# Expert loop: a Pool-to-Vector hand-off around the early row gathers and the second block's weight split

A Trainium2 kernel in raw Bass, reviewed for correctness before it was run.

## The reference

~~~python
import math
import jax
import jax.numpy as jnp
from jax import lax
import numpy as np
D_MODEL = 1024
BATCH = 1
SEQ = 1024
DEPTH = 2
N_MIXERS = 2
N_SWA_LAYERS = (DEPTH + 1) // 2
N_DIFF_LAYERS = DEPTH // 2
HEAD_DIM = 64
QBLK = 128
SWA_HEADS = D_MODEL // HEAD_DIM
SWA_KV_HEADS = SWA_HEADS // 4
SWA_GROUP = SWA_HEADS // SWA_KV_HEADS
WINDOW = 128
KBLK = QBLK + 2 * WINDOW
SWA_QKV_WIDTH = (SWA_HEADS + 2 * SWA_KV_HEADS) * HEAD_DIM
DIFF_HEADS = D_MODEL // (2 * HEAD_DIM)
DIFF_VDIM = 2 * HEAD_DIM
DIFF_QKV_WIDTH = 2 * DIFF_HEADS * HEAD_DIM * 2 + DIFF_HEADS * DIFF_VDIM
N_GROUPS = 4
EXPERTS_PER_GROUP = 8
N_EXPERTS = N_GROUPS * EXPERTS_PER_GROUP
TOP_K = 2
D_EXPERT = D_MODEL // 2
MOE_BLK = 128
NORM_EPS = 1e-6
SUBLN_EPS = 1e-5
kernel_name = "hybrid_swa_diffattn_hmoe_encoder"
def rmsnorm(x, g, eps=NORM_EPS):
    xf = x.astype(jnp.float32)
    y = xf * lax.rsqrt(jnp.mean(xf * xf, axis=-1, keepdims=True) + eps)
    return y.astype(x.dtype) * g
def alibi_slopes(n_heads):
    h = jnp.arange(1, n_heads + 1, dtype=jnp.float32)
    return jnp.exp2(-8.0 * h / n_heads)
def lambda_init_fn(layer_idx):
    return 0.8 - 0.6 * math.exp(-0.3 * layer_idx)
def windowed_gqa_attention(h, w_qkv, w_o, sink):
    b, s, _ = h.shape
    nb = s // QBLK
    qkv = h @ w_qkv
    q = qkv[..., :SWA_HEADS * HEAD_DIM]
    k = qkv[..., SWA_HEADS * HEAD_DIM:(SWA_HEADS + SWA_KV_HEADS) * HEAD_DIM]
    v = qkv[..., (SWA_HEADS + SWA_KV_HEADS) * HEAD_DIM:]
    q = q.reshape(b, s, SWA_KV_HEADS, SWA_GROUP, HEAD_DIM) * (HEAD_DIM ** -0.5)
    k = k.reshape(b, s, SWA_KV_HEADS, HEAD_DIM)
    v = v.reshape(b, s, SWA_KV_HEADS, HEAD_DIM)
    pad = ((0, 0), (WINDOW, WINDOW), (0, 0), (0, 0))
    kp = jnp.pad(k, pad)
    vp = jnp.pad(v, pad)
    qb = q.reshape(b, nb, QBLK, SWA_KV_HEADS, SWA_GROUP, HEAD_DIM).transpose(1, 0, 2, 3, 4, 5)
    slopes = alibi_slopes(SWA_HEADS).reshape(SWA_KV_HEADS, SWA_GROUP)[:, :, None, None]
    sink_l = sink.astype(jnp.float32).reshape(SWA_KV_HEADS, SWA_GROUP)[:, :, None, None]
    def block(args):
        qi, i = args
        start = i * QBLK
        kb = lax.dynamic_slice_in_dim(kp, start, KBLK, axis=1)
        vb = lax.dynamic_slice_in_dim(vp, start, KBLK, axis=1)
        qpos = start + jnp.arange(QBLK)
        kpos = start - WINDOW + jnp.arange(KBLK)
        dist = jnp.abs(qpos[:, None] - kpos[None, :])
        valid = (kpos[None, :] >= 0) & (kpos[None, :] < s) & (dist <= WINDOW)
        logits = jnp.einsum('bqkgd,bskd->bkgqs', qi, kb).astype(jnp.float32)
        logits = logits - slopes * dist.astype(jnp.float32)
        logits = jnp.where(valid, logits, -jnp.inf)
        m = jnp.maximum(jnp.max(logits, axis=-1, keepdims=True), sink_l)
        p = jnp.exp(logits - m)
        denom = jnp.sum(p, axis=-1, keepdims=True) + jnp.exp(sink_l - m)
        probs = (p / denom).astype(vb.dtype)
        return jnp.einsum('bkgqs,bskd->bqkgd', probs, vb)
    out = lax.map(block, (qb, jnp.arange(nb)))
    out = out.transpose(1, 0, 2, 3, 4, 5).reshape(b, s, SWA_HEADS * HEAD_DIM)
    return out @ w_o
def differential_attention(h, w_qkv, w_o, lam, subln_g, lambda_init):
    b, s, _ = h.shape
    nb = s // QBLK
    qk_w = 2 * DIFF_HEADS * HEAD_DIM
    qkv = h @ w_qkv
    q = qkv[..., :qk_w].reshape(b, s, DIFF_HEADS, 2, HEAD_DIM) * (HEAD_DIM ** -0.5)
    k = qkv[..., qk_w:2 * qk_w].reshape(b, s, DIFF_HEADS, 2, HEAD_DIM)
    v = qkv[..., 2 * qk_w:].reshape(b, s, DIFF_HEADS, DIFF_VDIM)
    lamf = lam.astype(jnp.float32)
    lam_full = (jnp.exp(jnp.sum(lamf[0] * lamf[1])) - jnp.exp(jnp.sum(lamf[2] * lamf[3]))
                + lambda_init)
    slopes = alibi_slopes(DIFF_HEADS)[None, :, None, None, None]
    kpos = jnp.arange(s)
    qb = q.reshape(b, nb, QBLK, DIFF_HEADS, 2, HEAD_DIM).transpose(1, 0, 2, 3, 4, 5)
    def block(args):
        qi, i = args
        qpos = i * QBLK + jnp.arange(QBLK)
        dist = jnp.abs(qpos[:, None] - kpos[None, :]).astype(jnp.float32)
        logits = jnp.einsum('bqhcd,bshcd->bhcqs', qi, k).astype(jnp.float32) - slopes * dist
        a = jax.nn.softmax(logits, axis=-1)
        wmap = a[:, :, 0] - lam_full * a[:, :, 1]
        return jnp.einsum('bhqs,bshe->bqhe', wmap.astype(v.dtype), v)
    o = lax.map(block, (qb, jnp.arange(nb)))
    o = o.transpose(1, 0, 2, 3, 4).reshape(b, s, DIFF_HEADS, DIFF_VDIM)
    o = rmsnorm(o, subln_g, eps=SUBLN_EPS) * (1.0 - lambda_init)
    return o.reshape(b, s, DIFF_HEADS * DIFF_VDIM) @ w_o
def hierarchical_moe(h, w_group, b_group, w_router, b_router, w_gate, w_up, w_down):
    b, s, d = h.shape
    x2 = h.reshape(b * s, d)
    n = x2.shape[0]
    lg = (x2 @ w_group + b_group).astype(jnp.float32)
    pg_all = jax.nn.softmax(lg, axis=-1)
    g = jnp.argmax(lg, axis=-1)
    pg = jnp.take_along_axis(pg_all, g[:, None], axis=1)[:, 0]
    le = (x2 @ w_router + b_router).astype(jnp.float32).reshape(n, N_GROUPS, EXPERTS_PER_GROUP)
    le = jnp.take_along_axis(le, g[:, None, None], axis=1)[:, 0]
    pe = jax.nn.softmax(le, axis=-1)
    top_p, top_i = lax.top_k(pe, TOP_K)
    top_p = top_p / jnp.sum(top_p, axis=-1, keepdims=True)
    weights = pg[:, None] * top_p
    eid = g[:, None] * EXPERTS_PER_GROUP + top_i
    flat_e = eid.reshape(-1)
    flat_w = weights.reshape(-1)
    flat_t = jnp.arange(n * TOP_K) // TOP_K
    order = jnp.argsort(flat_e)
    se, st, sw = flat_e[order], flat_t[order], flat_w[order]
    counts = jnp.zeros((N_EXPERTS,), jnp.int32).at[flat_e].add(1)
    padded = ((counts + MOE_BLK - 1) // MOE_BLK) * MOE_BLK
    start = jnp.cumsum(counts) - counts
    pend = jnp.cumsum(padded)
    pstart = pend - padded
    dest = pstart[se] + (jnp.arange(n * TOP_K) - start[se])
    cap = n * TOP_K + N_EXPERTS * MOE_BLK
    n_blocks = cap // MOE_BLK
    slot_tok = jnp.zeros((cap,), jnp.int32).at[dest].set(st)
    slot_w = jnp.zeros((cap,), x2.dtype).at[dest].set(sw.astype(x2.dtype))
    block_e = jnp.minimum(jnp.searchsorted(pend, jnp.arange(n_blocks) * MOE_BLK, side='right'),
                          N_EXPERTS - 1)
    xs = x2[slot_tok].reshape(n_blocks, MOE_BLK, d)
    def expert_block(args):
        xb, e = args
        hid = jax.nn.silu(xb @ w_gate[e]) * (xb @ w_up[e])
        return hid @ w_down[e]
    ys = lax.map(expert_block, (xs, block_e)).reshape(cap, d)
    out = jnp.zeros_like(x2).at[slot_tok].add(ys * slot_w[:, None])
    return out.reshape(b, s, d)
def setup_inputs(seed: int = 0) -> dict:
    key = jax.random.key(seed)
    ks = jax.random.split(key, 20)
    f32 = jnp.float32
    nrm = lambda k, shape, scale: jax.random.normal(k, shape, f32) * scale
    return {
        "x": jax.random.normal(ks[0], (BATCH, SEQ, D_MODEL), f32),
        "norm_mix": 1.0 + nrm(ks[1], (DEPTH, D_MODEL), 0.02),
        "norm_ffn": 1.0 + nrm(ks[2], (DEPTH, D_MODEL), 0.02),
        "swa_w_qkv": nrm(ks[3], (N_SWA_LAYERS, D_MODEL, SWA_QKV_WIDTH), D_MODEL ** -0.5),
        "swa_w_o": nrm(ks[4], (N_SWA_LAYERS, SWA_HEADS * HEAD_DIM, D_MODEL), (SWA_HEADS * HEAD_DIM) ** -0.5),
        "swa_sink": nrm(ks[5], (N_SWA_LAYERS, SWA_HEADS), 0.5),
        "diff_w_qkv": nrm(ks[6], (N_DIFF_LAYERS, D_MODEL, DIFF_QKV_WIDTH), D_MODEL ** -0.5),
        "diff_w_o": nrm(ks[7], (N_DIFF_LAYERS, DIFF_HEADS * DIFF_VDIM, D_MODEL), (DIFF_HEADS * DIFF_VDIM) ** -0.5),
        "diff_lambda": nrm(ks[8], (N_DIFF_LAYERS, 4, HEAD_DIM), 0.1),
        "diff_subln": 1.0 + nrm(ks[9], (N_DIFF_LAYERS, DIFF_VDIM), 0.02),
        "moe_w_group": nrm(ks[10], (DEPTH, D_MODEL, N_GROUPS), D_MODEL ** -0.5),
        "moe_b_group": nrm(ks[11], (DEPTH, N_GROUPS), 0.01),
        "moe_w_router": nrm(ks[12], (DEPTH, D_MODEL, N_EXPERTS), D_MODEL ** -0.5),
        "moe_b_router": nrm(ks[13], (DEPTH, N_EXPERTS), 0.01),
        "moe_w_gate": nrm(ks[14], (DEPTH, N_EXPERTS, D_MODEL, D_EXPERT), D_MODEL ** -0.5),
        "moe_w_up": nrm(ks[15], (DEPTH, N_EXPERTS, D_MODEL, D_EXPERT), D_MODEL ** -0.5),
        "moe_w_down": nrm(ks[16], (DEPTH, N_EXPERTS, D_EXPERT, D_MODEL), D_EXPERT ** -0.5),
        "final_norm": 1.0 + nrm(ks[17], (D_MODEL,), 0.02),
    }
def reference(x, norm_mix, norm_ffn, swa_w_qkv, swa_w_o, swa_sink, diff_w_qkv, diff_w_o,
              diff_lambda, diff_subln, moe_w_group, moe_b_group, moe_w_router, moe_b_router,
              moe_w_gate, moe_w_up, moe_w_down, final_norm):
    for i in range(DEPTH):
        hn = rmsnorm(x, norm_mix[i])
        j = i // N_MIXERS
        if i % N_MIXERS == 0:
            x = x + windowed_gqa_attention(hn, swa_w_qkv[j], swa_w_o[j], swa_sink[j])
        else:
            x = x + differential_attention(hn, diff_w_qkv[j], diff_w_o[j], diff_lambda[j],
                                           diff_subln[j], lambda_init_fn(i))
        x = x + hierarchical_moe(rmsnorm(x, norm_ffn[i]), moe_w_group[i], moe_b_group[i],
                                 moe_w_router[i], moe_b_router[i], moe_w_gate[i],
                                 moe_w_up[i], moe_w_down[i])
    return rmsnorm(x, final_norm)
_drawn_inputs = setup_inputs
def setup_inputs(seed=0):
    import zlib
    import numpy as np
    out = dict(_drawn_inputs(seed))
    spreads = {}
    factors = {}
    for name, (base, spread) in spreads.items():
        noise = np.random.default_rng([zlib.crc32(name.encode()), seed]).standard_normal(out[name].shape)
        drawn = base * np.exp(spread * noise) if base else spread * noise
        out[name] = jnp.asarray(drawn.astype(out[name].dtype))
    for name, factor in factors.items():
        out[name] = (out[name] * factor).astype(out[name].dtype)
    return out
~~~

## The kernel before

This version passed the check below.

Parts that the change does not touch are left out, as marked.

~~~python
import math
from contextlib import ExitStack
import concourse.bass as bass
from concourse import mybir
F32 = mybir.dt.float32
F32R = mybir.dt.float32r
I32 = mybir.dt.int32
ALU = mybir.AluOpType
ACT = mybir.ActivationFunctionType
AX = mybir.AxisListType.X
P = 128
T = 1024
D = 1024
NT = T // P
KD = D // P
HALF = 512
HEAD = 64
Q_SCALE = HEAD ** -0.5
NORM_EPS = 1e-6
SUBLN_EPS = 1e-5
MASKED = -1e30
HALVES = (slice(0, 64), slice(64, 128))
GROUPS = 4
PER_GROUP = 8
EXPERTS = GROUPS * PER_GROUP
HIDDEN = 512
KH = HIDDEN // P
TOP_K = 2
CAP = 96
SPARE = T * TOP_K // CAP
ROWS = EXPERTS + SPARE
COLS = ROWS + 2
EXTRA = 24
STEPS = T // CAP
PIECE = KD * HIDDEN // 2
EARLY = 4
# ... lines 37 to 43 left out
def wait_count(eng, sem, count):
    if not (isinstance(count, int) and count == 0):
        eng.wait_ge(sem, count)
def wait_apart(eng, sem, count, passed):
    eng.wait_ge(sem, count)
    eng.sem_inc(passed, 1)
class Trunk:
    def __init__(self, nc, stack):
        self.nc, self.stack, self.used = nc, stack, []
    def sem(self, name):
        handle = self.nc.alloc_semaphore(name=name)
        self.used.append(handle)
        return handle
    def lasting_sem(self, name):
        return self.nc.alloc_semaphore(name=name)
    def clear_semaphores(self):
        numbers = sorted(h.num for h in self.used)
        spans = []
        for n in numbers:
            if spans and spans[-1][1] == n:
                spans[-1][1] = n + 1
            else:
# ... lines 66 to 71 left out
        for h in self.used:
            self.nc.release_semaphore(h)
        self.used = []
def setup(t):
    nc = t.nc
    keep = t.stack.enter_context
    t.x = keep(nc.sbuf_tensor("x_res", [P, NT, D], F32))
    t.ident = keep(nc.sbuf_tensor("ident", [P, P], F32))
    t.zero_col = keep(nc.sbuf_tensor("zero_col", [P, 1], F32))
    t.eps_col = keep(nc.sbuf_tensor("eps_col", [P, 1], F32))
    t.weight = keep(nc.sbuf_tensor("choice_weight", [P, 2, NT], F32))
# ... lines 83 to 85 left out
    t.out_slot = keep(nc.sbuf_tensor("choice_slot", [P, 2 * NT], I32))
    t.shared = keep(nc.sbuf_tensor("shared", [P, 3 * 4 * 3 * P], F32))
# ... lines 88 to 100 left out
class Router:
    def __init__(self, t, keep):
        sb = lambda what, *shape: keep(t.nc.sbuf_tensor(f"router_{what}", [P, *shape], F32))
# ... lines 104 to 114 left out
class Gain:
    def __init__(self, t, keep):
        self.b, self.loaded = keep(t.nc.sbuf_tensor("gain_b", [P, D], F32)), t.lasting_sem("gain_loaded")
# ... lines 118 to 166 left out
class Norm:
# ... lines 168 to 206 left out
    def scalar(self, act, meanwhile=()):
        for tt in range(NT + 2):
# ... lines 209 to 219 left out
            if tt >= 2:
                done = tt - 2
                act.wait_ge(self.turned, done + 1)
                if self.tiles_T and done >= self.tiles_T:
                    act.wait_ge(self.used, done - self.tiles_T + 1)
                act.copy(self.tile_T(done) if self.tiles_T else self.hi[:, :, done * P:(done + 1) * P],
                         self.turned_tile(done)).then_inc(self.copied, 1)
    def vector(self, dve, meanwhile=(), second=None):
# ... lines 228 to 230 left out
        for tt in range(NT):
# ... lines 232 to 247 left out
            else:
                dve.scalar_tensor_tensor(
# ... lines 250 to 252 left out
                   .then_inc(self.hn_ready, 1)
            if not self.tiles_T and tt >= 2:
                self.low_part(dve, tt - 2)
            if 0 < tt - NT // 2 <= len(meanwhile):
# ... lines 257 to 273 left out
class Projections:
    COLS = 3 * P
# ... lines 276 to 282 left out
    def load(self, sp, step):
        raw = self.first_raw if isinstance(step, int) and step == 0 else self.raw
        at = 0
        for column, n in self.columns(step):
# ... lines 287 to 293 left out
    def high_part(self, act, step, j):
        first = isinstance(step, int) and step == 0
        if j == 0:
            act.wait_ge(self.loaded, 48 * step + 48)
# ... lines 298 to 301 left out
    def low_part(self, dve, step, j):
        first = isinstance(step, int) and step == 0
        dve.wait_ge(self.hi_done, 3 * step + j + 1)
        raw, cols = self.first_raw if first else self.raw, slice(j * P, (j + 1) * P)
        dve.tensor_tensor(self.lo[:, :, cols], raw[:, :, cols], self.hi[:, :, cols].bitcast(F32), ALU.subtract)\
           .then_inc(self.lo_done, 1)
    def tensor(self, pe, out, step, o, first, ks=range(KD)):
        j, n = self.order[o]
        if first and o == 0:
            for tt in range(NT - 2):
                self.norm.turn(pe, tt)
        if first and o == 1:
            self.norm.turn(pe, NT - 2)
            self.norm.turn(pe, NT - 1)
        if first and (o == 0 or (n == 1 and self.order[o - 1][1] == 0 and o < 4)):
            pe.wait_ge(self.norm.banks_read, (n + 1) * NT // 2)
        if n == 0 and 0 in ks:
            pe.wait_ge(self.lo_done, 3 * step + j + 1)
        cols, rows = slice(j * P, (j + 1) * P), slice(n * HALF, (n + 1) * HALF)
# ... lines 321 to 325 left out
class OutProjection:
# ... lines 327 to 356 left out
    def tensor(self, pe, tt):
        pe.wait_ge(self.o_lo_done, 2 * tt + 2)
        for k in range(KD):
# ... lines 360 to 362 left out
            for n in range(2):
                if k == 0 and tt >= 2:
                    pe.wait_ge(self.added, 2 * (tt - 2) + n + 1)
                cols = slice(n * HALF, (n + 1) * HALF)
# ... lines 367 to 377 left out
def windowed_attention(t, gain, w_qkv, w_o, sink, x_rows, args):
    nc = t.nc
    KV = 4
    QH = 4
    NQ = KV * QH
    WIN = 3 * P
# ... lines 384 to 386 left out
    TILES = sum(tiles)
    with ExitStack() as ctx:
        sb = lambda *a: ctx.enter_context(nc.sbuf_tensor(*a))
        S = ctx.enter_context(nc.psum_tensor("a0_S", [P, 4, HALF], F32))
        TO = ctx.enter_context(nc.psum_tensor("a0_TO", [P, 4, HALF], F32))
        TB, O = TO[:, 0:2, :], TO[:, 2:4, :]
# ... lines 393 to 427 left out
        with nc.Block() as block:
# ... lines 429 to 451 left out
            def _(act):
                norm.scalar(act, [lambda j=j: projections.high_part(act, 0, j) for j in range(3)])
                def group(g, last_group):
# ... lines 455 to 468 left out
                    for o in range(6):
# ... lines 470 to 478 left out
                        else:
                            for there in HALVES:
                                act.copy(k_hi[there, cols], out[0:64])
                            act.copy(kvT[:, cols], out).then_inc(hi_ready, 1)
                        if n == 1 and j < 2 and not last_group:
                            projections.high_part(act, g + 1, j)
                        if o in (3, 4):
                            exponentials(o - 3)
                    for i in range(NT):
# ... lines 488 to 494 left out
                        if i >= 1:
                            turned_out(i)
                        if i == 3 and not last_group:
                            projections.high_part(act, g + 1, 2)
                with act.Fori(0, KV - 1) as g:
# ... lines 500 to 509 left out
            def _(dve):
# ... lines 511 to 522 left out
                OWN = 4 + 5 * NT
# ... lines 524 to 531 left out
                def group(g, last_group):
# ... lines 533 to 596 left out
                    for i in range(2, NT):
# ... lines 598 to 600 left out
                        heads_out(i - 1)
                        if i in (2, 4) and not last_group:
                            projections.low_part(dve, g + 1, i // 2)
                    if last_group:
# ... lines 605 to 619 left out
            def _(pe):
                AHEAD, REST = {6: range(0, 2), 7: range(2, 3)}, range(3, KD)
                def group(g, first_group, last_group):
# ... lines 623 to 642 left out
                    def product(i):
# ... lines 644 to 660 left out
                        turn(1)
                        if i in AHEAD and not last_group:
                            projections.tensor(pe, projected(0), g + 1, 0, False, AHEAD[i])
                        if i >= 2:
# ... lines 665 to 670 left out
                    for o in range(6):
                        (j, n), out = projections.order[o], projected(o)
                        if o == 0 and not first_group:
                            projections.tensor(pe, out, g, o, False, REST)
                            continue
# ... lines 676 to 701 left out
def route(t, name, layer, moe):
    nc = t.nc
    NL = GROUPS + EXPERTS
    PAD = EXPERTS // 2
    PARTS = ((0, NT // 2), (NT // 2, NT))
    with ExitStack() as ctx:
        sb = lambda *a: ctx.enter_context(nc.sbuf_tensor(*a))
        ps = lambda *a: ctx.enter_context(nc.psum_tensor(*a))
# ... lines 710 to 744 left out
        diff, ex = v("diff", NT), moe.second_part
        pick = v("pick", 2, NT * EXPERTS)
        place, extra0, more = moe.place, v("extra0", 2 * NT), v("more", 2 * NT)
        over = v("over", EXPERTS * STEPS)
# ... lines 749 to 764 left out
        with nc.Block(no_gpsimd_drain=True) as block:
# ... lines 766 to 874 left out
            def _(dve):
# ... lines 876 to 948 left out
                own(ts_(expert[:, :], code[:, :, :].rearrange("p a b -> p (a b)"), -1.0, 64.0, ALU.mult, ALU.add))
                by_expert = pick[:, :, :].rearrange("p c (a b) -> p (c a) b", b=EXPERTS)
                over_slots = lambda a, n: a.unsqueeze(2).broadcast_to((P, 2 * NT, n))
                own(tt_(token_hot[:, :, :], hot[:, :, :].rearrange("p c (a b) -> p (c a) b", b=EXPERTS),
                        over_slots(token[:, :], EXPERTS), ALU.mult))
                dve.wait_ge(counted, 2)
                own(tt_(pick[:, :, :], hot[:, :, :], C_ps[:, 0:NT * EXPERTS].unsqueeze(1).broadcast_to((P, 2, NT * EXPERTS)), ALU.mult))
                own(red(place[:, :], by_expert, AX, ALU.add))
                def place_hots(c):
# ... lines 958 to 1003 left out
def differential_attention(t, w_qkv, w_o, lambda_init, x_rows, args):
    nc = t.nc
    HEADS = 8
    VD = 2 * HEAD
    QK = HEADS * 2 * HEAD
    SPAN = 2 * T - P
    with ExitStack() as ctx:
        sb = lambda *a: ctx.enter_context(nc.sbuf_tensor(*a))
        S = ctx.enter_context(nc.psum_tensor("a1_S", [P, 4, HALF], F32))
        TO = ctx.enter_context(nc.psum_tensor("a1_TO", [P, 4, HALF], F32))
        TB, O = TO[:, 0:2, :], TO[:, 2:4, :]
# ... lines 1015 to 1050 left out
        with nc.Block() as block:
# ... lines 1052 to 1071 left out
            def _(act):
# ... lines 1073 to 1078 left out
                def head(h, last_head):
# ... lines 1080 to 1093 left out
                    for o in range(6):
# ... lines 1095 to 1106 left out
                        else:
                            act.copy(vT[:, cols], out).then_inc(vT_ready, 1)
                            act.wait_ge(v_turned, 2 * h + n + 1)
                            act.copy(v_rows[:, 4 * n:4 * n + 4, :], TB[:, n, :].rearrange("p (a b) -> p a b", b=VD))\
                               .then_inc(v_rows_ready, 1)
                        if n == 1 and j < 2 and not last_head:
                            projections.high_part(act, h + 1, j)
                        if o == 4:
                            exponentials(0)
                    for i in range(NT):
# ... lines 1117 to 1123 left out
                        for b in range(2):
                            act.wait_ge(m_turned, 2 * n + b + 1)
                            act.copy(mixT[:, i % 2, b * HALF:(b + 1) * HALF], TB[:, b, :]).then_inc(mixT_ready, 1)
                        if i == 3 and not last_head:
                            projections.high_part(act, h + 1, 2)
                        if i >= 3:
# ... lines 1130 to 1145 left out
            def _(dve):
# ... lines 1147 to 1163 left out
                OWN = 2 * NT + 1
                def head(h, last_head):
# ... lines 1166 to 1195 left out
                    for o in range(6):
# ... lines 1197 to 1209 left out
                        if j < 2:
                            last.then_inc(parts_ready, 1)
                        if n == 1 and j < 2 and not last_head:
                            projections.low_part(dve, h + 1, j)
                        if o == 4:
                            biased_scores(0)
                            mix(0)
                    for i in range(NT):
# ... lines 1218 to 1221 left out
                        if i > 0:
                            mix(i)
                        if i == 4 and not last_head:
                            projections.low_part(dve, h + 1, 2)
                    head_out(NT - 2)
# ... lines 1227 to 1255 left out
            def _(pe):
                REST = range(4, KD)
                def head(h, first_head, last_head):
# ... lines 1259 to 1304 left out
                    for o in range(6):
                        (j, n), out = projections.order[o], projected(o)
                        if o == 4:
                            pe.wait_ge(parts_ready, 4 * h + 1)
                        projections.tensor(pe, out, h, o, first_head, REST if o == 0 and not first_head else range(KD))
                        if o == 4:
                            pe.wait_ge(parts_ready, 4 * h + 4)
# ... lines 1312 to 1336 left out
def final_norm(t, out):
    nc = t.nc
    BUFS = 8
    with ExitStack() as ctx:
        sb = lambda *a: ctx.enter_context(nc.sbuf_tensor(*a))
# ... lines 1342 to 1382 left out
class Experts:
    def __init__(self, t, name, w_gate, w_up, w_down, dram, ctx):
        nc = t.nc
        sb = lambda *a: ctx.enter_context(nc.sbuf_tensor(*a))
        self.t, self.name = t, name
        self.weights = (w_gate, w_up, w_down)
        self.hn_rows, self.out_rows = dram
        self.raw = [sb(f"{name}_raw_gate", [P, KD * HIDDEN], F32), t.shared[:, 0:KD * HIDDEN],
                    sb(f"{name}_raw_down", [P, KD * HIDDEN], F32)]
        self.table = sb(f"{name}_table", [CAP, EXPERTS + EXTRA], I32)
        self.control = sb(f"{name}_control", [1, COLS + 1], I32)
        self.xg = sb(f"{name}_xg", [CAP, D], F32)
        s = lambda what: t.sem(f"{name}_{what}")
        self.gathered = t.lasting_sem(f"{name}_gathered")
        names = ("gate", "up", "down")
        self.raw_loaded = [[s(f"{w}_loaded_{piece}") for piece in range(2)] for w in names]
        self.hi_done, self.lo_done = ([s(f"{w}_{n}") for w in names] for n in ("hi_done", "lo_done"))
        self.hi, self.lo = ([sb(f"{name}_{n}_{w}", [P, KD * HIDDEN], F32R) for w in names[:2]] for n in ("hi", "lo"))
        in_lo = lambda a, n: self.lo[1][:, a:a + 2 * NT * n].rearrange("p (c n) -> p c n", n=n)
        self.place_hot, self.token_hot = in_lo(0, CAP), in_lo(2 * NT * CAP, EXPERTS)
        self.place, self.row, self.token, self.slot_of_row = (
            sb(f"{name}_{what}", [P, 2 * NT], F32) for what in ("place", "row", "token", "slot_of_row"))
        self.count_up = sb(f"{name}_count_up", [P, CAP], F32)
        self.spare_ps = ctx.enter_context(nc.psum_tensor(f"{name}_spare", [P, HALF], F32))
        self.group_parts = sb(f"{name}_group_parts", [P, NT, GROUPS], F32)
        self.group_share, self.second_part, self.first_share = (
            sb(f"{name}_{what}", [P, NT], F32) for what in ("group_share", "second_part", "first_share"))
    def load(self, sp, w, piece, expert, to=None):
        to = w if to is None else to
        k = KH if w == 2 else KD
        cut = slice(piece * PIECE, (piece + 1) * PIECE)
        rows = self.weights[w][expert].rearrange("(p k) n -> p (k n)", k=k) if isinstance(expert, int) else \
            self.weights[w][bass.ds(expert, 1)].rearrange("e (p k) n -> p (e k n)", k=k)
        sp.dma_start(self.raw[to][:, cut], rows[:, cut]).then_inc(self.raw_loaded[to][piece], 16)
    def high_part(self, act, w, piece):
        cut = slice(piece * PIECE, (piece + 1) * PIECE)
        act.copy(self.hi[w][:, cut], self.raw[w][:, cut]).then_inc(self.hi_done[w], 1)
    def low_part(self, eng, w, b, piece):
        eng.wait_ge(self.hi_done[w], 2 * b + piece + 1)
        cut = slice(piece * PIECE, (piece + 1) * PIECE)
        eng.tensor_tensor(self.lo[w][:, cut], self.raw[w][:, cut], self.hi[w][:, cut].bitcast(F32), ALU.subtract)\
           .then_inc(self.lo_done[w], 1)
    def gather(self, pool, rows):
        pool.indirect_dma_start(out=self.xg[:, :], out_offset=None, in_=self.hn_rows,
                                in_offset=bass.IndirectOffsetOnAxis(rows, 0)).then_inc(self.gathered, 16)
    def run(self, load_next):
        t, nc, name = self.t, self.t.nc, self.name
        with ExitStack() as ctx:
            sb = lambda *a: ctx.enter_context(nc.sbuf_tensor(*a))
            ps = lambda *a: ctx.enter_context(nc.psum_tensor(*a))
            self.hi.append(sb(f"{name}_hi_down", [P, KH * D], F32R))
            self.lo.append(sb(f"{name}_lo_down", [P, KH * D], F32R))
            hi, lo, lo_done = self.hi, self.lo, self.lo_done
            in_down = lambda a, n: lo[2][:, a:a + 2 * NT * n].rearrange("p (c n) -> p c n", n=n)
            extra_place_hot, extra_token_hot = in_down(0, CAP), in_down(2 * NT * CAP, EXTRA)
            extra_row_hot = in_down(2 * NT * (CAP + EXTRA), EXTRA)
            pick, xg, gathered = sb(f"{name}_pick", [CAP, 1], I32), self.xg, self.gathered
            x_hi, x_lo = sb(f"{name}_x_hi", [P, KD * CAP], F32R), sb(f"{name}_x_lo", [P, KD * CAP], F32R)
            gated = sb(f"{name}_gated", [CAP, HIDDEN], F32)
            hid = sb(f"{name}_hid", [CAP, HIDDEN], F32)
            h_hi, h_lo = sb(f"{name}_h_hi", [P, KH * CAP], F32R), sb(f"{name}_h_lo", [P, KH * CAP], F32R)
            y = sb(f"{name}_y", [CAP, D], F32)
            G, U, HT = ps(f"{name}_G", [P, HALF], F32), ps(f"{name}_U", [P, HALF], F32), ps(f"{name}_HT", [P, HALF], F32)
            Y, XT = ps(f"{name}_Y", [P, 2, HALF], F32), ps(f"{name}_XT", [P, 2, HALF], F32)
            s = lambda what: t.sem(f"{name}_{what}")
            gate_done, up_done, down_done = s("gate_done"), s("up_done"), s("down_done")
            picked, x_turned, x_hi_done, x_lo_done = s("picked"), s("x_turned"), s("x_hi"), s("x_lo")
            gated_done, hid_done, h_turned, h_hi_done, h_lo_done = s("gated"), s("hid"), s("h_turned"), s("h_hi"), s("h_lo")
            pick_seen = s("pick_seen")
            extra_hot, extra_listed, extra_tabled, extra_ready, weighed = s("extra_hot"), s("extra_listed"), s("extra_tabled"), s("extra_ready"), s("weighed")
            extra_ps = self.spare_ps[0:CAP, 0:EXTRA]
            y_copied, y_stored = s("y_copied"), t.lasting_sem(f"{name}_y_stored")
            def steady_blocks(eng):
                return eng.value_load(self.control[0:1, 0:1], min_val=EXPERTS - 3, max_val=ROWS - 3)
            def in_turn(eng, step):
                last = steady_blocks(eng) + 2
                step(0, True, False)
                step(1, False, False)
                with eng.Fori(2, last) as b:
                    step(b, False, False)
                step(last, False, True)
                return last
            with nc.Block(no_gpsimd_drain=True) as block:
                @block.sync
                def _(sp):
                    def load(w, piece, b, expert):
                        sp.wait_ge(lo_done[w], 2 * b + piece - 1)
                        self.load(sp, w, piece, expert)
                    def expert_of(b):
                        return sp.value_load(self.control[0:1, bass.ds(b + 1, 1)], min_val=0, max_val=EXPERTS - 1)
                    last = steady_blocks(sp) + 2
                    for w in range(2):
                        for piece in range(2):
                            load(w, piece, 1, 1)
                    second = expert_of(2)
                    for w in range(2):
                        for piece in range(2):
                            load(w, piece, 2, second)
                    for piece in range(2):
                        load(2, piece, 1, 1)
                    with sp.Fori(2, last) as b:
                        following, expert = expert_of(b + 1), expert_of(b)
                        for w in range(2):
                            for piece in range(2):
                                load(w, piece, b + 1, following)
                        for piece in range(2):
                            load(2, piece, b, expert)
                    expert = expert_of(last)
                    for piece in range(2):
                        sp.wait_ge(lo_done[0], 2 * last + 1 + piece)
                        self.load(sp, 2, piece, expert, 0)
                    load_next(sp)
                @block.gpsimd
                def _(pool):
                    def gather_first(b):
                        pool.wait_ge(x_turned, 2 * b)
                        self.gather(pool, self.table[:, b:b + 1])
                    def gather(b):
                        pool.wait_ge(gathered, 16 * b)
                        pool.tensor_copy(pick[:, :], self.table[:, b:b + 1] if isinstance(b, int) else self.table[:, bass.ds(b, 1)])\
                            .then_inc(picked, 1)
                        pool.wait_ge(x_turned, 2 * b)
                        wait_apart(pool, picked, b - 3, pick_seen)
                        self.gather(pool, pick[:, :])
                    def store(b):
                        pool.wait_ge(y_copied, b + 1)
                        rows = self.out_rows.rearrange("(r c) n -> r c n", c=CAP)
                        pool.dma_start(rows[b] if isinstance(b, int) else rows[bass.ds(b, 1)].rearrange("r c n -> (r c) n"),
                                       y[:, :]).then_inc(y_stored, 16)
                    last = steady_blocks(pool) + 2
                    for b in range(1, 4):
                        gather_first(b)
                    store(0)
                    pool.wait_ge(extra_ready, 1)
                    with pool.Fori(2, last - 1) as b:
                        gather(b + 2)
                        store(b - 1)
                    for b in (last - 2, last - 1, last):
                        store(b)
                    wait_apart(pool, y_stored, 16 * (last + 1), pick_seen)
                    for m in range(EARLY):
                        gather_back(t, pool, m, t.first_back[m], t.first_gathered[m])
                def times(pe, out, left, right, K, N, piece):
                    (l_hi, l_lo), (r_hi, r_lo) = left, right
                    for k in range(piece * K // 2, (piece + 1) * K // 2):
                        rows = slice(k * CAP, (k + 1) * CAP)
                        for n in range(N // HALF):
                            cols = slice(k * N + n * HALF, k * N + (n + 1) * HALF)
                            pe.matmul(out[n], l_hi[:, rows], r_hi[:, cols], start=(k == 0), stop=False)
                            pe.matmul(out[n], l_lo[:, rows], r_hi[:, cols], start=False, stop=False)
                            last = pe.matmul(out[n], l_hi[:, rows], r_lo[:, cols], start=False, stop=(k == K - 1))
                    return last
                @block.tensor
                def _(pe):
                    def turn_x(b):
                        pe.wait_ge(gathered, 16 * (b + 1))
                        wait_count(pe, x_lo_done, 2 * b)
                        for half in range(2):
                            for k in range(4):
                                kk = 4 * half + k
                                last = pe.transpose(XT[:, half, k * CAP:(k + 1) * CAP], xg[:, kk * P:(kk + 1) * P],
                                                    t.ident[0:CAP, 0:CAP])
                            last.then_inc(x_turned, 1)
                    def turn_h(b):
                        pe.wait_ge(hid_done, b + 1)
                        wait_count(pe, h_lo_done, b)
                        for k in range(KH):
                            last = pe.transpose(HT[:, k * CAP:(k + 1) * CAP], hid[:, k * P:(k + 1) * P],
                                                t.ident[0:CAP, 0:CAP])
                        last.then_inc(h_turned, 1)
                    def down(b, last=False):
                        w = 0 if last else 2
                        pe.wait_ge(h_lo_done, b + 1)
                        wait_count(pe, y_copied, b)
                        for piece in range(2):
                            pe.wait_ge(lo_done[w], 2 * b + piece + (3 if last else 1))
                            times(pe, (Y[0:CAP, 0, :], Y[0:CAP, 1, :]), (h_hi, h_lo), (hi[w], lo[w]), KH, D, piece)\
                                .then_inc(down_done, 1)
                    def step(b, first, last):
                        if not first:
                            pe.wait_ge(gated_done, b)
                        for piece in range(2):
                            pe.wait_ge(x_lo_done, 2 * b + piece + 1)
                            pe.wait_ge(lo_done[0], 2 * b + piece + 1)
                            times(pe, (G[0:CAP, :],), (x_hi, x_lo), (hi[0], lo[0]), KD, HIDDEN, piece).then_inc(gate_done, 1)
                        if not first:
                            turn_h(b - 1)
                            pe.wait_ge(hid_done, b)
                        for piece in range(2):
                            pe.wait_ge(lo_done[1], 2 * b + piece + 1)
                            times(pe, (U[0:CAP, :],), (x_hi, x_lo), (hi[1], lo[1]), KD, HIDDEN, piece).then_inc(up_done, 1)
                        if not last:
                            turn_x(b + 1)
                        if first:
                            extra_table()
                        else:
# ... lines 1579 to 1613 left out
                        if not first:
                            h_part(b - 1)
                            split(0, b + 1, 0)
                        split(0, b + 1, 1)
                        if not last:
                            split(1, b + 1, 0)
                            x_part(b + 1)
                            split(1, b + 1, 1)
                        if not (first or last):
                            split(2, b, 0)
                        if not first:
                            y_part(b - 1)
                        if not (first or last):
                            split(2, b, 1)
                    x_part(0)
                    split(2, 0, 0, True)
                    split(2, 0, 1, True)
                    last = in_turn(act, step)
                    h_part(last)
                    y_part(last)
                @block.vector
                def _(dve):
                    def x_part(b):
                        for half in range(2):
                            dve.wait_ge(x_hi_done, 2 * b + half + 1)
                            cut = slice(half * 4 * CAP, (half + 1) * 4 * CAP)
                            dve.tensor_tensor(x_lo[:, cut], XT[:, half, 0:4 * CAP], x_hi[:, cut].bitcast(F32), ALU.subtract)\
                               .then_inc(x_lo_done, 1)
                    def h_part(b):
                        dve.wait_ge(h_hi_done, b + 1)
                        dve.tensor_tensor(h_lo[:, :], HT[:, 0:KH * CAP], h_hi[:, :].bitcast(F32), ALU.subtract)\
                           .then_inc(h_lo_done, 1)
                    def gate_times_up(b):
                        dve.wait_ge(gated_done, b + 1)
                        dve.wait_ge(up_done, 2 * b + 2)
                        dve.tensor_tensor(hid[:, :].rearrange("q (k p) -> q p k", k=KH), gated[:, :]
                                          .rearrange("q (p k) -> q p k", k=KH), U[0:CAP, :]
                                          .rearrange("q (p k) -> q p k", k=KH), ALU.mult).then_inc(hid_done, 1)
                    def first_step():
                        for piece in range(2):
                            self.low_part(dve, 0, 1, piece)
                        x_part(1)
                        gate_times_up(0)
                        for piece in range(2):
                            self.low_part(dve, 1, 1, piece)
                        dve.wait_ge(extra_tabled, 1)
                        dve.tensor_copy(self.table[:, EXPERTS:], extra_ps).then_inc(extra_ready, 1)
                        for piece in range(2):
                            self.low_part(dve, 2, 0, piece)
                    def choice_weights():
                        own = Step(dve, weighed)
                        own(dve.tensor_reduce(self.group_share[:, :], self.group_parts[:, :, :], AX, ALU.add))
                        own(dve.reciprocal(self.group_share[:, :], self.group_share[:, :]))
                        own(dve.tensor_scalar(self.first_share[:, :], self.second_part[:, :], 1.0, None, ALU.add))
                        own(dve.reciprocal(self.first_share[:, :], self.first_share[:, :]))
                        own(dve.tensor_tensor(t.weight[:, 0, :], self.group_share[:, :], self.first_share[:, :], ALU.mult))
                        dve.tensor_tensor(t.weight[:, 1, :], t.weight[:, 0, :], self.second_part[:, :], ALU.mult)
                    def step(b, first, last):
                        if first:
                            first_step()
                            return
                        h_part(b - 1)
                        self.low_part(dve, 0, b + 1, 0)
                        self.low_part(dve, 0, b + 1, 1)
                        if not last:
                            self.low_part(dve, 1, b + 1, 0)
                            x_part(b + 1)
                            self.low_part(dve, 1, b + 1, 1)
                        gate_times_up(b)
                        if not last:
                            self.low_part(dve, 2, b, 0)
                            self.low_part(dve, 2, b, 1)
                        if isinstance(b, int) and b == 1:
                            choice_weights()
                    def extra_hots():
                        own = Step(dve, extra_listed)
                        over_slots = lambda a, n: a.unsqueeze(2).broadcast_to((P, 2 * NT, n))
                        own(dve.tensor_tensor(extra_row_hot, over_slots(self.row[:, :], EXTRA),
                                              self.count_up[:, EXPERTS:EXPERTS + EXTRA].unsqueeze(1).broadcast_to((P, 2 * NT, EXTRA)),
                                              ALU.is_equal))
                        own(dve.tensor_tensor(extra_token_hot, extra_row_hot.bitcast(F32), over_slots(self.token[:, :], EXTRA), ALU.mult))
                        own(dve.scalar_tensor_tensor(out=self.slot_of_row[:, :], in0=self.row[:, :], scalar=float(CAP),
                                                     in1=self.place[:, :], op0=ALU.mult, op1=ALU.add))
                        dve.tensor_copy(t.out_slot[:, :], self.slot_of_row[:, :])
                        dve.tensor_tensor(extra_place_hot, self.place[:, :].unsqueeze(2).broadcast_to((P, 2 * NT, CAP)),
                                          self.count_up[:, :].unsqueeze(1).broadcast_to((P, 2 * NT, CAP)), ALU.is_equal)\
                           .then_inc(extra_hot, 1)
                    x_part(0)
                    self.low_part(dve, 0, 0, 1)
                    for piece in range(2):
                        self.low_part(dve, 1, 0, piece)
                    extra_hots()
                    last = in_turn(dve, step)
                    h_part(last)
def mixture(t, name, args, layer, load_next):
    with ExitStack() as ctx:
        moe = Experts(t, name, args["moe_w_gate"][layer], args["moe_w_up"][layer], args["moe_w_down"][layer],
                      t.dram, ctx)
        route(t, f"{name}r", layer, moe)
        moe.run(load_next)
def program(nc, args, out, stages=99):
    with ExitStack() as stack:
        t = Trunk(nc, stack)
        dram = lambda n, shape, dt: nc.dram_tensor(n, shape, dt, kind="Internal").ap()
        t.dram = (dram("hn_rows", (T, D), F32), dram("out_rows", (ROWS * CAP, D), F32))
        setup(t)
        if stages >= 1:
            windowed_attention(t, args["norm_mix"][0:1, :], args["swa_w_qkv"][0], args["swa_w_o"][0],
                               args["swa_sink"][0:1, :], args["x"][0], args)
        if stages >= 2:
            def for_attention(sp):
                t.gain.load(sp, args["norm_mix"][1:2, :])
                load_lambda(t, sp, args["diff_lambda"][0], args["diff_subln"][0])
            mixture(t, "m0", args, 0, for_attention)
            t.clear_semaphores()
        if stages >= 3:
            differential_attention(t, args["diff_w_qkv"][0], args["diff_w_o"][0], 0.8 - 0.6 * math.exp(-0.3), dram("x_rows", (T, D), F32), args)
        if stages >= 4:
            mixture(t, "m1", args, 1, lambda sp: t.gain.load(sp, args["final_norm"].unsqueeze(0)))
        if stages >= 5:
            return final_norm(t, out)
        stored = t.sem("out_stored")
        with nc.Block() as block:
            @block.sync
            def _(sp):
                for tt in range(NT):
                    sp.dma_start(out[0, tt * P:(tt + 1) * P, :], t.x[:, tt, :]).then_inc(stored, 16)
                sp.wait_ge(stored, 16 * NT)
_INS = ("x", "norm_mix", "norm_ffn", "swa_w_qkv", "swa_w_o", "swa_sink", "diff_w_qkv", "diff_w_o", "diff_lambda",
        "diff_subln", "moe_w_group", "moe_b_group", "moe_w_router", "moe_b_router", "moe_w_gate", "moe_w_up",
        "moe_w_down", "final_norm")
def kernel(**inputs):
# ... lines 1746 to 1750 left out
    for name in _INS:
        a = np.ascontiguousarray(inputs[name])
        arrays[f"in_{name}_dram"] = a
        args[name] = nc.dram_tensor(f"in_{name}_dram", a.shape, mybir.dt.from_np(a.dtype), kind="ExternalInput").ap()
    out = nc.dram_tensor("out_0_dram", (1, T, D), F32, kind="ExternalOutput").ap()
# ... lines 1756 to 1759 left out
~~~

## The change

The first row gathers are issued by the GpSimd queue while the Vector engine runs long weight-split subtractions with two SBUF inputs, and both use the port pair they share. The change makes the Vector engine pause in block 1, between the two halves of the next gate weight's low part, until the queue has got past the gather for block 3. A small memset of the index column `pick`, placed after that gather, raises a new semaphore `fourth_asked`, which the Vector engine waits for. The queue also waits for it, so that later writes of `pick` follow the memset.

~~~diff
--- before.py
+++ after.py
@@ -1447,9 +1447,9 @@
             s = lambda what: t.sem(f"{name}_{what}")
             gate_done, up_done, down_done = s("gate_done"), s("up_done"), s("down_done")
             picked, x_turned, x_hi_done, x_lo_done = s("picked"), s("x_turned"), s("x_hi"), s("x_lo")
             gated_done, hid_done, h_turned, h_hi_done, h_lo_done = s("gated"), s("hid"), s("h_turned"), s("h_hi"), s("h_lo")
-            pick_seen = s("pick_seen")
+            pick_seen, fourth_asked = s("pick_seen"), s("fourth_asked")
             extra_hot, extra_listed, extra_tabled, extra_ready, weighed = s("extra_hot"), s("extra_listed"), s("extra_tabled"), s("extra_ready"), s("weighed")
             extra_ps = self.spare_ps[0:CAP, 0:EXTRA]
             y_copied, y_stored = s("y_copied"), t.lasting_sem(f"{name}_y_stored")
             def steady_blocks(eng):
@@ -1511,8 +1511,10 @@
                                        y[:, :]).then_inc(y_stored, 16)
                     last = steady_blocks(pool) + 2
                     for b in range(1, 4):
                         gather_first(b)
+                    pool.memset(pick[:, :], 0).then_inc(fourth_asked, 1)
+                    pool.wait_ge(fourth_asked, 1)
                     store(0)
                     pool.wait_ge(extra_ready, 1)
                     with pool.Fori(2, last - 1) as b:
                         gather(b + 2)
@@ -1673,8 +1675,10 @@
                             first_step()
                             return
                         h_part(b - 1)
                         self.low_part(dve, 0, b + 1, 0)
+                        if isinstance(b, int) and b == 1:
+                            dve.wait_ge(fourth_asked, 1)
                         self.low_part(dve, 0, b + 1, 1)
                         if not last:
                             self.low_part(dve, 1, b + 1, 0)
                             x_part(b + 1)
~~~

## The check

The check is the build for the chip, then a run in the instruction-level simulator with its race detector on. The run must end, and the outputs must be finite and agree with the reference within bounds. The ways it can end:

A. it passes
B. a data race: two accesses to the same memory (SBUF, PSUM or DRAM) that nothing orders, a PSUM bank conflict among them
C. a semaphore race: a wait that different increments can meet, or an increment or clear that is not ordered with a wait and can change what the wait sees
D. deadlock or hang: instructions wait on each other for ever, whether the build finds the cycle, the simulator stops, or the run times out
E. NaN or inf turns up in an output or on the way
F. wrong values: finite, but they differ from the reference by more than the check allows
G. a read of memory that was never written or still holds another tile's data, or an access out of bounds
H. the build refuses the kernel: no space, an operand or instruction that the hardware rules do not allow, or a check of the builder such as low-precision accumulation
I. the chip stops the program with an error

## The review, before the run

The change adds one semaphore, one write of `pick` and two waits. Added waits cannot remove any existing ordering. The risks are therefore a cycle, the new write, and what the build accepts.

**Deadlock (the place that deserves the least trust).** In `step(1)` the Vector engine stops at `dve.wait_ge(fourth_asked, 1)`. The memset that raises it follows `gather_first(3)`, which waits `x_turned >= 6`. Each `turn_x` adds 2, so this needs `turn_x(0)`, `turn_x(1)` and `turn_x(2)`, and the last of these runs inside TensorE's `step(1)`.

What TensorE needs before and inside `turn_x(2)`:
- `gated_done >= 1` comes from ScalarE's work on block 0.
- `x_lo_done >= 3` and `>= 4` come from `x_part(0)` and from `x_part(1)` in `first_step`, which are already past.
- `lo_done[0] >= 3` and `>= 4` come from `low_part(dve, 0, 1, piece)` in `first_step`, also past.
- `turn_h(0)` needs `hid_done >= 1`, from `gate_times_up(0)` in `first_step`. Its `h_lo_done` count is 0, so `wait_count` emits nothing.
- `lo_done[1] >= 3` and `>= 4` come from `low_part(dve, 1, 1, piece)` in `first_step`.
- `turn_x(2)` itself needs `gathered >= 48` and `x_lo_done >= 4`. The gather of block 2 waits only for `x_turned >= 4`, that is, for `turn_x(1)` in TensorE's `step(0)`.

None of these lies behind the new wait. In the visible code `down` or `extra_table` comes after `turn_x`, so block 0's down product is not in the chain either.

Before the wait the Vector engine runs `h_part(0)` and `low_part(dve, 0, 2, 0)`. These need `h_hi_done >= 1` and `hi_done[0] >= 5`, which ScalarE produces from TensorE's gate product and `turn_h(0)`. SP's reload of gate piece 0 waits `lo_done[0] >= 3`, which is past. The Pool's memset precedes `store(0)`, so `y_copied` is not in the chain. There is no cycle.

**Counts.** `fourth_asked` receives one increment per run and has two waits of 1. The guard `isinstance(b, int) and b == 1` holds only for `step(1, False, False)`. `last` is at least 31, so block 1 is never the last, and the Fori body passes a register and skips the wait.

**Semaphore reuse.** Each mixture builds its own handle through `t.sem`. m0's handle is cleared by `t.clear_semaphores()` after the block in which both waits sit, like its neighbours. Only the memset can meet the wait.

**`pick`.** No one reads it before the loop, because `gather_first` indexes `self.table[:, b:b + 1]` directly. The memset and the first `tensor_copy` into `pick` are both on GpSimd, and program order alone would not order the Q7 cores. `pool.wait_ge(fourth_asked, 1)` stands between them. Indirect reads of `pick` still follow `picked`, and rewrites still follow `gathered >= 16 * b`. Bytes inherited from the router's freed tensors are safe: the memset comes after `x_turned >= 6`, behind the router's block and behind gathers 0 to 2.

**Buffers around the pause.** `low_part(dve, 0, 2, 1)` only runs later. SP's reload of that half waits on its `lo_done` and TensorE's block 2 waits on the same counter, so both slip with it. `xg` stays guarded by `x_turned`.

**Shapes, dtypes and build.** `pick` is `[CAP, 1]` int32 in SBUF and is set to 0 by an engine that may write SBUF. Two waits in a row on the Vector engine already occur in `gate_times_up`, and three occur before the gate matmul. One more semaphore per mixture should fit, though the total is not visible. No values change, so the numerics are unchanged.

Chances: A 91%, B 2%, C 1%, D 3%, E 0.5%, F 0.5%, G 0.5%, H 1%, I 0.5%.

Forecast: A

## The result

The version passed the check. It also gave the right result on a Trainium2 chip.

## An earlier try

An earlier version of this change failed with a data race:

~~~text
RaceCondition: Single-core race (core 0)
WRITE(m0_pick) without proper synchronization with prior op WRITE(m0_pick) which is Pool instruction #30, but this WRITE is only synchronized with Pool instructions through #25.
Prior Instruction I-4356 :  PL Memset out=[dt.int32@m0_pick_set:[[1, 96], [1, 1]]] mode=Const constant=0  update:S[m0_fourth_asked]++1
Current Instruction I-4370 :  PL TensorCopy out=[dt.int32@m0_pick_set:[[1, 96], [1, 1]]] in=[dt.int32@m0_table_set:R[Pool_tmp_4373][[56, 96], [1, 1]]]  update:S[m0_picked]++1
~~~

From that version to this one:

~~~diff
--- before.py
+++ after.py
@@ -1507,18 +1507,19 @@
                     def store(b):
                         pool.wait_ge(y_copied, b + 1)
                         rows = self.out_rows.rearrange("(r c) n -> r c n", c=CAP)
                         pool.dma_start(rows[b] if isinstance(b, int) else rows[bass.ds(b, 1)].rearrange("r c n -> (r c) n"),
                                        y[:, :]).then_inc(y_stored, 16)
                     last = steady_blocks(pool) + 2
                     for b in range(1, 4):
                         gather_first(b)
                     pool.memset(pick[:, :], 0).then_inc(fourth_asked, 1)
+                    pool.wait_ge(fourth_asked, 1)
                     store(0)
                     pool.wait_ge(extra_ready, 1)
                     with pool.Fori(2, last - 1) as b:
                         gather(b + 2)
                         store(b - 1)
                     for b in (last - 2, last - 1, last):
                         store(b)
                     wait_apart(pool, y_stored, 16 * (last + 1), pick_seen)
                     for m in range(EARLY):
~~~

## Which parts matter

Each of these was run through the same check:

- the change without its part at lines 1515 to 1515 (from `store(0)`) of the kernel before: deadlocked ("DeadlockException: Deadlock detected! / simulate(): machine quiescent with 5 timeline(s) still parked — deadlock: /   core 0 I-10490: parked on SemWait { wait: SyncWait { sync_type: semaphore, id: 163, ant_name: Some("m0_gate_lo_done"), wait_mode: sem_ge_reg, wait_value: None, wait_reg: Some("SP_tmp_4255") }, receive_overhead_ns: 0 }")
- the change without its part at lines 1677 to 1677 (from `self.low_part(dve, 0, b + 1, 1)`) of the kernel before: passed the check

## Why

The change adds one semaphore, one write of `pick` and two waits. Three runs, each without one part of the change, show what the parts do.

**The extra write of `pick`.** `pool.memset(pick[:, :], 0).then_inc(fourth_asked, 1)` exists to carry the increment, but it also writes 96 int32 elements. The next writer in code order is `pool.tensor_copy(pick[:, :], ...)` in `gather`, inside the Fori. Both are on GpSimd.

The line that orders them is `pool.wait_ge(fourth_asked, 1)`, directly after the memset. The earlier try lacked only that line and failed with a write-against-write race on `m0_pick`. The memset was Pool instruction #30, while the copy was "only synchronized with Pool instructions through #25".

The other waits on the way do not cover the memset:
- `gathered` is raised by the gathers, and gathers 0 to 3 all precede the memset in code order.
- `extra_ready` is raised in the Vector engine's `first_step`, before that engine waits for `fourth_asked`.
- `y_copied` counts ScalarE's work on block 0. Nothing visible makes it depend on the Vector engine's work past its new wait.

The first reader of `pick` is the gather inside the loop. That gather waits on `picked`, which the `tensor_copy` raises, and `gather_first` takes its indices from `self.table[:, b:b + 1]`, so the zeros are not used as row numbers.

**The wait on the Vector engine.** In `step(1)` it stands after `low_part(dve, 0, b + 1, 0)` and before `low_part(dve, 0, b + 1, 1)`. The increment needs `gather_first(3)` to pass `x_turned >= 6`, hence `turn_x(2)` in TensorE's `step(1)`.

For that, TensorE needs `x_lo_done >= 4`, `lo_done[0] >= 4`, `lo_done[1] >= 4` and `hid_done >= 1`. All four are met once the Vector engine's `first_step` is done; one of block 0's gate increments is made in code left out. TensorE also needs `gated_done >= 1`, which `gate_times_up(0)` has already waited for, and `gathered >= 48`, whose gather 2 needs `turn_x(1)`. Nothing visible makes the increment depend on Vector work past the wait, and the passing run agrees.

**Losing the increment.** The run without the Pool part left no one to raise `fourth_asked`, and it deadlocked. The printed waiter is SP on `m0_gate_lo_done`, with its threshold in a register.

In SP's code order the gate loads for blocks 1 and 2 use constant thresholds, so this wait is in the Fori or after it. On the first trip, b = 2, `load(w, piece, b + 1, following)` asks for 5 for piece 0 and 6 for piece 1. Five have been made when the Vector engine stops: two each for blocks 0 and 1, of which one for block 0 comes from code left out, and one for block 2. The sixth is the line after its wait.

By this count SP waits at piece 1 of that trip for the Vector engine, and the Vector engine waits for an increment that no longer exists. The message does not print the threshold.

**What each part is for.** Without the Vector engine's wait the version still passed. That wait keeps no data right; it only moves work in time. The Pool's own wait is needed because the memset was added.

The increment says only that the Pool got past the memset. It does not say that gather 3 has landed. TensorE still learns that from `pe.wait_ge(gathered, 16 * (b + 1))`.

**What is not settled.** No run shows whether the pause saves time. A `fourth_asked` increment carried by an instruction that writes nothing was not run. No run shows that the unordered writes of the earlier try would give wrong rows on the chip.

## On a chip

The result states that this version was also right on a Trainium2 chip, so the values are not in doubt for that run. The simulator pass leaves open whether the pause relieves the port pair that VectorE and GpSimd share: the Trainium skill (SBUF — State Buffer) says that a Vector instruction with two SBUF inputs contends with a GpSimd instruction that reads SBUF, but it also reports a probe in which `tensor_tensor` did not stall a DMA, and no timing is shown here.

## The review in hindsight

The forecast was right. The deciding steps were the two hardest ones. The deadlock walk traced the increment back through `x_turned >= 6` to `turn_x(2)` and found no Vector work later than `first_step` in the chain. The `pick` paragraph named `pool.wait_ge(fourth_asked, 1)` as the line between the memset and the first `tensor_copy`, and the earlier try failed for want of exactly that line.

One reason is true in general but does not by itself show a hazard for these two writes. The review wrote that "program order alone would not order the Q7 cores". The Trainium skill (GPSIMD Engine Reference) describes the hazard for partitions that a different core wrote, with each core serving its own 16. Both writes here cover the same 96 partitions, so the page does not show stale or swapped bytes for them. The race detector asks for the wait all the same, so the conclusion stands.

The review did not separate the wait that correctness needs from the one that only shifts work. The run without the Vector engine's wait shows that it was the second kind.

## What to carry to other kernels

When an instruction is added only to carry a semaphore increment, treat its write as a real one and find the writers and readers of that memory before and after it. A later write on the same GpSimd queue still needed a semaphore wait to satisfy the race detector. When a wait is added, list everything its increment needs, through the other engines too, and check that none of it lies after the wait in the waiter's own code. Check also that the increment is there: without it, this kernel's engines stopped, and the stall was reported at another engine's wait on another semaphore.
